# A change to a kernel

A Trainium2 kernel in raw Bass. Each change is traced through the code before it is run; then its result is given, and at the end why.

## The inputs

From the reference program:

~~~python
D_MODEL = 1024
BATCH = 1
SEQ = 256
DEPTH = 2
GRID_W = 64
CTX_LEN = 256
FNET_GROUPS = 4
FNET_GROUP_DIM = 128
FNET_WIDTH = FNET_GROUPS * FNET_GROUP_DIM
NA_HEADS = 8
NA_HEAD_DIM = 64
NA_WIDTH = NA_HEADS * NA_HEAD_DIM
NA_KH = 8
NA_KW = 16
NA_SCALE = NA_HEAD_DIM ** -0.5
MLA_HEADS = 8
MLA_Q_LORA = 256
MLA_KV_LORA = 128
MLA_NOPE_DIM = 64
MLA_ROPE_DIM = 32
MLA_V_DIM = 64
MLA_WIDTH = MLA_HEADS * MLA_V_DIM
MLA_SCALE = (MLA_NOPE_DIM + MLA_ROPE_DIM) ** -0.5
ATTN_BLOCK = 128
ROPE_BASE = 10000.0
N_BRANCH = 3
BRANCH_DIM = 512
FFN_HIDDEN = -(-8 * D_MODEL // (3 * 256)) * 256
NORM_EPS = 1e-5
DEEPNORM_ALPHA = (2 * DEPTH) ** 0.25
DEEPNORM_BETA = (8 * DEPTH) ** -0.25
IN_SIZES = (FNET_WIDTH, NA_WIDTH, NA_WIDTH, NA_WIDTH, MLA_Q_LORA, MLA_KV_LORA, MLA_ROPE_DIM, N_BRANCH * D_MODEL)
IN_DIM = int(sum(IN_SIZES))
IN_OFFSETS = [int(v) for v in np.cumsum(IN_SIZES)[:-1]]
N_MIXERS = 2
N_LAYERS_A = (DEPTH + N_MIXERS - 1) // N_MIXERS
LRU_WIDTH = D_MODEL
def setup_inputs(seed=0):
    out = dict(first_inputs(seed))
    for name, value in second_inputs(seed + 1).items():
        if name != "x":
            out[name + "_2"] = value
    return out
def setup_inputs(seed=0):
    import zlib
    import numpy as np
    out = dict(_drawn_inputs(seed))
    spreads = {}
    factors = {'c_ctx': 3.597,
     'b_mod': 3.173,
     'mla_q_norm_g': 8.0,
     'mla_kv_norm_g': 8.0,
     'w_qr': 4.685,
     'na_rpb': 8.0,
     'norm_mix_g_2': 3.459,
     'lru_b_y_2': 8.0,
     'lru_b_in_2': 6.433,
     'lru_conv_b_2': 5.9,
     'lru_b_a_2': 8.0,
     'lru_b_x_2': 8.0,
     'lru_b_out_2': 22.759,
     'norm_ffn_g_2': 3.703,
     'pool_scale_2': 4.201}
    for name, (base, spread) in spreads.items():
        noise = np.random.default_rng([zlib.crc32(name.encode()), seed]).standard_normal(out[name].shape)
        drawn = base * np.exp(spread * noise) if base else spread * noise
        out[name] = jnp.asarray(drawn.astype(out[name].dtype))
    for name, factor in factors.items():
        out[name] = (out[name] * factor).astype(out[name].dtype)
    return out
~~~

## The kernel

This version passes the check below. Parts that the changes do not touch are left out, as marked.

~~~python
from contextlib import ExitStack
import numpy as np
import concourse.bass as bass
from concourse import mybir
F32 = mybir.dt.float32
F32R = mybir.dt.float32r
ALU = mybir.AluOpType
ACT = mybir.ActivationFunctionType
AX = mybir.AxisListType
P = 128
D = 1024
KT = D // P
SEQ = 256
CTX = 256
TOK = SEQ + CTX
# ... lines 16 to 26 left out
C_ID, C_COS, C_SIN, C_WIN, C_ROT, C_SEL = 0, 128, 384, 640, 704, 736
C_KEEP = 768
# ... lines 29 to 44 left out
def constants():
# ... lines 46 to 50 left out
    for half in range(2):
# ... lines 52 to 61 left out
    t[:, C_SEL:C_SEL + 32] = np.tile(np.eye(32), (4, 1))
# ... lines 63 to 69 left out
    for half in range(2):
        rows = slice(half * P, half * P + P)
        at = C_DFT + 256 + half * SEQ
# ... lines 73 to 77 left out
        for half in range(2):
# ... lines 79 to 87 left out
class Counts:
    def __init__(self, eng, sems, own, dry=False):
        self.eng, self.sems, self.names, self.dry = eng, sems, own, dry
        self.start = {n: 0 for n in sems}
        self.count = {n: 0 for n in own}
        self.turn, self.stride = None, {}
        self.bank = {}
    def s(self, name):
        return self.start[name]
    def value(self, name, value):
        if self.turn is not None and self.stride.get(name):
            assert value > 0, (name, value)
            return self.turn * self.stride[name] + value
        assert value > 0 or self.dry, (name, value)
        return value
    def at(self, name, further=0):
        return self.value(name, self.start[name] + further)
    def own(self, name):
        return self.value(name, self.count[name])
    def up(self, name, by=1):
        assert name in self.names, name
        self.count[name] += by
        return self.sems[name]
OWN = {
    "sp": ["pair0_loaded", "pair1_loaded", "tokens_loaded", "vectors_loaded", "chunk0_loaded", "chunk1_loaded",
           "chunk2_loaded", "chunk3_loaded", "side_loaded", "out_done"],
    "act": ["weight_high", "act_read", "act_done", "x_normed", "modulated", "root_done",
# ... lines 115 to 121 stand in the diff
           "values_done", "features_done", "tokens_done", "squares_summed", "qkv_done", "rotary_done", "x_turned",
           "vectors_turned"],
    "pool": ["pool_done", "gated_done", "square_added"],
}
def build(nc, A, out, const):
    stack = ExitStack()
    offset = [16512]
    def sb(name, shape, dt=F32, at=None):
        size = 4
        for s in shape[1:]:
            size *= s
        if at is None:
            at = offset[0]
            offset[0] += (size + 31) // 32 * 32
        assert at + size <= 229344, (name, at + size)
        return nc.alloc_sbuf_tensor_at(name, list(shape), dt, offset=at)
    X = sb("X", [P, KT, TOK])
# ... lines 139 to 141 left out
    AL = sb("AL", [P, KT, TOK], F32R)
    SH = sb("SH", [P, 4, KT, P], F32R)
    SL = sb("SL", [P, 4, KT, P], F32R)
    RAW = [sb(f"RAW{p}", [P, KT, 2 * P]) for p in range(2)]
    SIDE = sb("SIDE", [P, KT, 512])
    YH_AT = offset[0]
    YH = sb("YH", [P, 4, TOK], F32R)
    YL = sb("YL", [P, 4, TOK], F32R)
    MACC = sb("MACC", [P, KT, TOK])
    VEC = sb("VEC", [P, 4, P])
    MODT = sb("MODT", [P, 4, 48, 3])
    CC = sb("CC", [P, KT, 32])
    CON = sb("CON", [P, C_KEEP])
    ONES = sb("ONES", [P, P])
# ... lines 156 to 161 stand in the diff
    FT = reg("FT", 0, [P, 4, TOK])
    U = reg("U", 2048, [P, 2, 4, 256])
    DFT = reg("DFT", 4096, [P, 1280])
    NQ = reg("NQ", 0, [P, 4, TOK])
    NK = reg("NK", 2048, [P, 4, TOK])
    NV = reg("NV", 4096, [P, 4, 512])
    BIAS = reg("BIAS", 6144, [P, HEADS, 6, GRID_W])
    RPB = reg("RPB", 10240, [P, HEADS, RPB_RUN])
    Q96 = reg("Q96", 0, [P, HEADS, TOK])
    K96 = reg("K96", 4096, [P, HEADS, TOK])
    MV = reg("MV", 8192, [P, 4, 512])
    SQ3 = reg("SQ3", 8192, [P, 3, TOK])
    RT = reg("RT", 9728, [P, 2, TOK])
    CQ = reg("CQ", 11264, [P, 2, TOK])
    CKV = reg("CKV", 12288, [P, TOK])
    KR = reg("KR", 12800, [P, TOK])
    ROPET = reg("ROPET", 10240, [P, 2, 256])
    PR = reg("PR", 10240, [P, 2, TOK])
    PTS = [reg("PTS", 11264, [P, 2, 4, 256]),
           SIDE[:, 0:4, :].rearrange("p a b -> p (a b)").rearrange("p (i j q) -> p i j q", i=2, j=4)]
    GATE = reg("GATE", 11264, [P, 4, TOK])
# ... lines 183 to 188 left out
    SQR = reg("SQR", 11264, [P, 2, TOK])
    MU = reg("MU", 11776, [P, TOK])
    RSTD = reg("RSTD", 12288, [P, TOK])
    VAR = reg("VAR", 12800, [P, TOK])
    NT = reg("NT", 0, [P, 2, TOK])
    A32 = reg("A32", 1024, [P, 2, TOK])
    XIN = nc.alloc_sbuf_tensor_at("XIN", [P, 4, D], F32, offset=16512 + 16384 * 5 + 16384 * 3)
    EARLY1, EARLY2, EARLY3 = (sb(f"EARLY{j + 1}", [P, KT, 512], at=at)
                              for j, at in enumerate((AH_AT, AL_AT, YH_AT)))
    VROWS = reg("VROWS", 8192, [P, 4, P])
# ... lines 199 to 204 left out
    MIX, BT = (MACC[:, 4 * j:4 * j + 4, :].rearrange("p g (t n) -> p g t n", t=2) for j in range(2))
# ... lines 206 to 208 left out
    PS = [stack.enter_context(nc.psum_tensor(f"ps{b}", [P, 512], F32)) for b in range(8)]
    sem = {n: stack.enter_context(nc.semaphore(n)) for names in OWN.values() for n in names}
    Y8H, Y8L = (y[:, :, :].rearrange("p a b -> p (a b)").rearrange("p (k n) -> p k n", k=KT) for y in (YH, YL))
    IDENT = CON[:, C_ID:C_ID + P]
# ... lines 213 to 217 left out
    place, tile_, row_ = {}, 0, 0
# ... lines 219 to 221 left out
        place[name] = (tile_, row_)
# ... lines 223 to 226 left out
    def mod(mat, chunk, v, k=None):
# ... lines 228 to 231 left out
    bmod = [("b_mod", 0), ("b_mod", 48), ("b_mod_2", 0), ("b_mod_2", 48)]
    def rows(w):
        return w.rearrange("(k p) n -> p k n", p=P)
    def gather_flipped(e):
        blocks = MODROW[:, :].rearrange("p (q a r) -> p q a r", q=4, a=4)
        for a in range(4):
            ins = e.matmul(PS[5][32 * a:32 * a + 32, 0:12], CON[:, C_SEL:C_SEL + 32], blocks[:, :, a, 0:3],
                           start=True, stop=True)
        return ins
    class Side:
        def __init__(self, mat, chunk, per_turn=0):
            self.mat, self.chunk, self.per_turn = mat, chunk, per_turn
        def at(self, K):
            return self.chunk if not self.per_turn or K.turn is None else K.turn * self.per_turn + self.chunk
# ... lines 246 to 251 stand in the diff
                e.wait_ge(sem["values_done"], K.at("values_done"))
            src = rows(wmod[self.mat])
# ... lines 254 to 259 stand in the diff
                e.wait_ge(sem["side_added"], K.at("side_added", j))
            for b in (4, 5):
                reader, count = K.bank[b]
                e.wait_ge(sem[reader], K.value(reader, count))
            for k in range(KT):
                g = k % 4
                ins = e.matmul(PS[4][32 * g:32 * g + 32, :], CC[:, k, :], SIDE[:, k, :], start=k < 4, stop=k >= 4)
            ins.then_inc(K.up("side_rows"), 1)
        def flip(self, e, K, j):
            e.wait_ge(sem["side_rows"], K.at("side_rows", j + 1))
            e.transpose(MODROW[:, :], PS[4][:, :]).then_inc(K.up("side_flipped"), 1)
        def pe_turn(self, e, K, j):
            e.wait_ge(sem["side_flipped"], K.at("side_flipped", j + 1))
            gather_flipped(e).then_inc(K.up("side_turned"), 1)
            for b in (4, 5):
                K.bank[b] = ("side_added", K.s("side_added") + j + 1)
        def dve(self, e, K, j):
            e.wait_ge(sem["side_turned"], K.at("side_turned", j + 1))
            c = self.at(K)
            name, first = bmod[self.mat]
            t, r = place[name]
            dyn = K.turn is not None and self.per_turn
            dst = MODT[:, self.mat, bass.ds(4 * c, 4), :] if dyn else MODT[:, self.mat, 4 * c:4 * c + 4, :]
            bias = VEC[:, t, bass.ds(4 * c + (r + first), 4)] if dyn else VEC[:, t, r + first + 4 * c:r + first + 4 * c + 4]
# ... lines 284 to 289 stand in the diff
        func = ACT.Copy
        offs = (0, P, 0, P)
        read = "aaaa"
        rhs = (AH, AL)
        tokens = (0, TOK)
        nxt = None
        loaded = False
        ready = None
        hold = False
        def __init__(self, w=None, cols=None, tokens=None, offs=None, rhs=None, rhs_count=KT, side=None, ready=None,
                     dst=None, func=None, scale=1.0, layer=0, col=0, h0=0, krow=0, kt=None, per_turn=0, tile0=0, b=0,
                     half=0, u=0, first=True, stats=None, mean=True, folded=False, prep=None,
                     by_k=False, late=0):
            self.w, self.cols, self.rhs_count, self.side, self.dst, self.scale = w, cols, rhs_count, side, dst, scale
            self.layer, self.col, self.h0, self.krow, self.per_turn, self.tile0 = layer, col, h0, krow, per_turn, tile0
# ... lines 305 to 321 left out
        def load(self, e, K):
            for p in range(2):
                if K.s("products"):
                    e.wait_ge(sem["weight_low"], K.at("weight_low", 2 * p - 6))
# ... lines 326 to 331 left out
        def split_dve(self, e, K, m):
# ... lines 333 to 335 left out
            e.tensor_tensor(SL[:, m, 0:kt, :], RAW[p][:, 0:kt, o:o + P], SH[:, m, 0:kt, :].bitcast(F32),
                            ALU.subtract).then_inc(K.up("weight_low"), 1)
        def order(self):
            first = 4 if self.by_k else 2 if self.late else 0
# ... lines 340 to 346 left out
        def pe(self, e, K):
# ... lines 348 to 350 left out
            for m, k in self.order():
# ... lines 352 to 356 left out
                if k == 0:
                    e.wait_ge(sem["weight_low"], K.at("weight_low", m - 3))
                    reader, count = K.bank[self.bank0 + m]
                    e.wait_ge(sem[reader], K.value(reader, count))
# ... lines 361 to 367 left out
                ins = e.matmul(ps, SL[:, m, k, :], xh, start=False, stop=k == self.kt - 1)
                if k == self.kt - 1:
                    ins.then_inc(K.up("products"), 1)
# ... lines 371 to 392 left out
        def dve(self, e, K):
            for m in range(4):
                if self.side and m == 0 and (self.by_k or self.hold):
                    self.side.flip(e, K, 0)
                if self.side and m == 3 and not (self.by_k or self.hold):
                    self.side.flip(e, K, 0)
                e.wait_ge(sem["products"], K.at("products", m + 1))
                self.read_dve(e, K, m)
                if m == 3 and self.side:
# ... lines 402 to 407 stand in the diff
            pass
        def read_dve(self, e, K, m):
            pass
    class First:
        def __init__(self, unit):
            self.unit = unit
            unit.loaded = True
        def sp(self, e, K):
            self.unit.load(e, K)
        def pe(self, e, K):
            pass
# ... lines 419 to 422 left out
        def dve(self, e, K):
            for m in range(4):
                self.unit.split_dve(e, K, m)
# ... lines 426 to 431 left out
    class Copied(Columns):
        read = "aaaa"
        def read_act(self, e, K, m):
            c0, c1 = self.wide(m)
            e.activation(self.dst(m), PS[m][:, 0:c1 - c0], self.func, scale=self.scale).then_inc(K.up("act_read"), 1)
# ... lines 437 to 444 left out
    class GeluLru(Gelu):
# ... lines 446 to 449 left out
        def act(self, e, K):
# ... lines 451 to 454 left out
            for k in range(KT):
                e.wait_ge(sem["one_minus_a2"], K.at("one_minus_a2", 4 * (k // 4) + 4))
# ... lines 457 to 464 left out
        def scan(self, e, K, half):
# ... lines 466 to 468 left out
            e.tensor_tensor(GI[:, t, :], GI[:, t, :], LT[:, t, :], ALU.mult).then_inc(K.up("dve_done"), 1)
            e.wait_ge(sem["dve_done"], K.own("dve_done"))
            for k in range(4 * half, 4 * half + 4):
                e.tensor_tensor_scan(XC[:, k, :], LA[:, k, :], GI[:, k, :], 0.0, ALU.mult, ALU.add) \
                    .then_inc(K.up("scanned"), 1)
        def dve(self, e, K):
            for half in range(2):
                t = slice(4 * half, 4 * half + 4)
                e.wait_ge(sem["decay_done"], K.at("decay_done", 4 * half + 4))
                e.tensor_tensor(XR[:, t, 0:SEQ], LA[:, t, :], LA[:, t, :], ALU.mult).then_inc(K.up("dve_done"), 1)
                e.wait_ge(sem["dve_done"], K.own("dve_done"))
                e.scalar_tensor_tensor(out=LT[:, t, :], in0=XR[:, t, 0:SEQ], scalar=1.0, in1=LT[:, t, :], op0=ALU.add,
                                       op1=ALU.mult).then_inc(K.up("one_minus_a2", 4), 4)
            for m in (0, 1):
                self.nxt.split_dve(e, K, m)
            self.scan(e, K, 0)
            for m in (2, 3):
                self.nxt.split_dve(e, K, m)
            self.scan(e, K, 1)
    class Values(Columns):
        read = "aaaa"
        hold = True
        def pe(self, e, K):
            for m in range(4):
                e.wait_ge(sem["weight_low"], K.at("weight_low", m - 3))
            for t in range(4):
                if t == 2 and self.side:
                    self.side.pe_rows(e, K, 0)
                reader, count = K.bank[t]
                e.wait_ge(sem[reader], K.value(reader, count))
                for k in range(KT):
# ... lines 500 to 502 left out
                    ins = e.matmul(PS[t][:, :], xl, SH[:, :, k, :], start=False, stop=k == KT - 1)
                ins.then_inc(K.up("products"), 1)
# ... lines 505 to 515 left out
    class Branch(Columns):
# ... lines 517 to 519 left out
        def read_dve(self, e, K, m):
# ... lines 521 to 524 left out
            if self.b == 0:
                e.tensor_tensor(acc, ps, gate, ALU.mult).then_inc(K.up("dve_read"), 1)
                return
            tmp = HT[:, m % 2, c0:c1]
            e.tensor_tensor(tmp, ps, gate, ALU.mult).then_inc(K.up("dve_read"), 1)
            e.wait_ge(sem["dve_read"], K.own("dve_read"))
            e.tensor_tensor(acc, acc, tmp, ALU.add).then_inc(K.up("dve_done"), 1)
            e.wait_ge(sem["dve_done"], K.own("dve_done"))
            if self.b == 2:
                e.tensor_copy(HH[:, i, c0:c1], acc).then_inc(K.up("dve_done"), 1)
                e.wait_ge(sem["dve_done"], K.own("dve_done"))
                e.tensor_tensor(HL[:, i, c0:c1], acc, HH[:, i, c0:c1].bitcast(F32), ALU.subtract) \
                    .then_inc(K.up("hidden_low"), 1)
    def stats_pool(e, K, first, tokens, mean):
        c0, c1 = tokens
        def total(t):
            e.wait_ge(sem["dve_read"], K.at("dve_read", t % 4 + 1))
# ... lines 542 to 545 left out
            e.tensor_tensor(S1[:, c0:c1], so_far, X[:, t, c0:c1], ALU.add).then_inc(K.up("pool_done"), 1)
        def add_square(t):
            e.wait_ge(sem["tile_squared"], K.at("tile_squared", t + 1 if first else t - 2))
            if t > 1:
                e.wait_ge(sem["square_added"], K.own("square_added"))
            e.tensor_tensor(S2[:, c0:c1], S2[:, c0:c1], SQR[:, t % 2, c0:c1], ALU.add).then_inc(K.up("square_added"), 1)
# ... lines 552 to 557 left out
    class Residual(Columns):
        read = "dddd"
        stats = True
        def read_dve(self, e, K, m):
# ... lines 562 to 565 left out
            for s, c in enumerate(range(c0, c1, SEQ)):
                ins = e.scalar_tensor_tensor(out=X[:, i, c:c + SEQ], in0=PS[m][:, c:c + SEQ], scalar=self.scale(s, i),
                                             in1=X[:, i, c:c + SEQ], op0=ALU.mult, op1=ALU.add)
                ins.then_inc(K.up("dve_read" if c + SEQ == c1 else "dve_done"), 1)
        def dve(self, e, K):
            if self.first and self.stats and K.turn is not None:
                e.wait_ge(sem["pool_done"], K.at("pool_done"))
                e.wait_ge(sem["tile_squared"], K.at("tile_squared"))
            if self.prep:
                self.prep(e, K)
            super().dve(e, K)
# ... lines 577 to 584 left out
            e.wait_ge(sem["dve_read"], K.at("dve_read", m))
# ... lines 586 to 601 left out
                e.wait_ge(sem["dve_read"], K.at("dve_read", m - 1))
# ... lines 603 to 610 left out
            e.tensor_tensor(HT[:, j, c0:c1], PS[m][:, 0:c1 - c0], SG[:, j, c0:c1], ALU.mult).then_inc(K.up("dve_read"), 1)
            e.wait_ge(sem["dve_read"], K.own("dve_read"))
            e.tensor_copy(HH[:, h, c0:c1], HT[:, j, c0:c1]).then_inc(K.up("dve_done"), 1)
            e.wait_ge(sem["dve_done"], K.own("dve_done"))
# ... lines 615 to 628 left out
            e.wait_ge(sem["dve_read"], K.own("dve_read"))
            e.tensor_copy(HH[:, h, 0:SEQ], ht).then_inc(K.up("dve_done"), 1)
            e.wait_ge(sem["dve_done"], K.own("dve_done"))
# ... lines 632 to 643 left out
    class Norm:
# ... lines 645 to 654 left out
        def pe(self, e, K):
# ... lines 656 to 659 left out
            if self.stats:
                c0, c1 = self.tokens
                reader, count = K.bank[6]
# ... lines 663 to 667 left out
        def pe_sums(self, e, K):
# ... lines 669 to 673 left out
                e.wait_ge(sem["dve_done"], K.at("dve_done"))
            for b in (6, 7):
                reader, count = K.bank[b]
# ... lines 677 to 680 left out
            ins = e.matmul(PS[7][:, 0:n], ONES[:, :], S2[:, c0:c1], start=True, stop=whole)
            if self.paired:
# ... lines 683 to 685 left out
                ins = e.matmul(PS[7][:, 0:n], ONES[:, :], SQR[:, 1, n:2 * n], start=False, stop=True)
# ... lines 687 to 703 left out
                e.tensor_scalar(MU[:, c0:c1], PS[6][:, 0:n], 1.0 / D, None, ALU.mult).then_inc(K.up("dve_done"), 1)
                e.wait_ge(sem["dve_done"], K.own("dve_done"))
                e.tensor_tensor(var, MU[:, c0:c1], MU[:, c0:c1], ALU.mult).then_inc(K.up("dve_done"), 1)
                e.wait_ge(sem["dve_done"], K.own("dve_done"))
                e.scalar_tensor_tensor(out=var, in0=PS[7][:, 0:n], scalar=1.0 / D, in1=var, op0=ALU.mult,
                                       op1=ALU.subtract).then_inc(K.up("dve_done"), 1)
                e.wait_ge(sem["dve_done"], K.own("dve_done"))
# ... lines 711 to 720 left out
        def dve(self, e, K):
            c0, c1 = self.tokens
            if self.prep:
                self.prep(e, K)
            if not self.split:
                self.dve_spread(e, K)
            e.wait_ge(sem["dve_done"], K.own("dve_done"))
            def centre(k):
                t = NT[:, k % 2, c0:c1]
                if k >= 2:
                    r = "x_normed" if self.write_x or self.to != "a" else "modulated"
                    e.wait_ge(sem[r], K.at(r, k - 1))
                if self.mean:
                    if k >= 2 or self.split:
                        e.tensor_tensor(t, X[:, k, c0:c1], MU[:, c0:c1], ALU.subtract).then_inc(K.up("dve_done"), 1)
                        e.wait_ge(sem["dve_done"], K.own("dve_done"))
                    e.tensor_tensor(t, t, RSTD[:, c0:c1], ALU.mult).then_inc(K.up("centred"), 1)
                else:
                    e.tensor_tensor(t, X[:, k, c0:c1], RSTD[:, c0:c1], ALU.mult).then_inc(K.up("centred"), 1)
            centre(0)
            for k in range(KT):
                if k + 1 < KT:
                    centre(k + 1)
                if self.to == "a":
                    e.wait_ge(sem["modulated"], K.at("modulated", k + 1))
                    a = A32[:, k % 2, c0:c1]
                    e.tensor_copy(AH[:, k, c0:c1], a).then_inc(K.up("dve_done"), 1)
                    e.wait_ge(sem["dve_done"], K.own("dve_done"))
                    e.tensor_tensor(AL[:, k, c0:c1], a, AH[:, k, c0:c1].bitcast(F32), ALU.subtract) \
                        .then_inc(K.up("input_low"), 1)
# ... lines 751 to 753 left out
                e.wait_ge(sem["dve_read"], K.at("dve_read"))
# ... lines 755 to 763 left out
                e.wait_ge(sem["centred"], K.at("centred", k + 1))
# ... lines 765 to 775 left out
                        e.wait_ge(sem["input_low"], K.at("input_low", k - 1))
# ... lines 777 to 800 left out
        def dve(self, e, K):
            self.norm.dve_spread(e, K)
# ... lines 803 to 808 left out
            e.wait_ge(sem["input_low"], K.at("input_low"))
# ... lines 810 to 817 left out
            e.wait_ge(sem["dve_read"], K.at("dve_read"))
# ... lines 819 to 893 left out
        def dve(self, e, K):
            for s in range(self.streams):
                for gp in range(2):
                    e.wait_ge(sem["branch_high"], K.at("branch_high", 2 * s + gp + 1))
                    y = slice(2 * gp, 2 * gp + 2), slice(s * SEQ, (s + 1) * SEQ)
                    e.tensor_tensor(YL[:, y[0], y[1]], PS[4 + gp][:, :].rearrange("p (g n) -> p g n", g=2),
                                    YH[:, y[0], y[1]].bitcast(F32), ALU.subtract).then_inc(K.up("branch_low"), 1)
# ... lines 901 to 904 left out
        def dve(self, e, K):
            e.wait_ge(sem["rpb_loaded"], K.at("rpb_loaded"))
            e.wait_ge(sem["act_read"], K.at("act_read"))
            for h in range(HEADS):
                base = RPB[:, h, 0:RPB_RUN]
                skew = bass.AP(base.tensor, base.offset + RPB_RUN - 1, [list(base.ap[0]), [-31, 6], [-1, GRID_W]])
                win = CON[:, C_WIN:C_WIN + GRID_W].unsqueeze(1).to_broadcast([P, 6, GRID_W])
                e.tensor_tensor(BIAS[:, h, :, :], skew, win, ALU.min).then_inc(K.up("bias_done"), 1)
    class Attention:
        SCORES = (6, 7, 2, 3)
        TURNED = (5, 1)
# ... lines 916 to 1036 left out
                    e.wait_ge(sem["dve_done"], K.own("dve_done"))
# ... lines 1038 to 1043 left out
                e.wait_ge(sem["dve_done"], K.own("dve_done"))
# ... lines 1045 to 1143 left out
            e.tensor_tensor(SM_ROPE[64:96, 0, :], PS[6][64:96, 0:SEQ], SIN, ALU.mult).then_inc(K.up("dve_done"), 1)
            e.wait_ge(sem["dve_done"], K.own("dve_done"))
            e.tensor_tensor(KR[64:96, 0:SEQ], KR[64:96, 0:SEQ], COS, ALU.mult).then_inc(K.up("dve_done"), 1)
            e.wait_ge(sem["dve_done"], K.own("dve_done"))
# ... lines 1148 to 1151 left out
            e.wait_ge(sem["dve_done"], K.own("dve_done"))
# ... lines 1153 to 1158 left out
            e.wait_ge(sem["dve_done"], K.own("dve_done"))
# ... lines 1160 to 1168 left out
                e.tensor_tensor(t, rotated, sin, ALU.mult).then_inc(K.up("dve_done"), 1)
                e.tensor_tensor(q, q, cos, ALU.mult).then_inc(K.up("dve_done"), 1)
                e.wait_ge(sem["dve_done"], K.own("dve_done"))
# ... lines 1172 to 1192 left out
            e.wait_ge(sem["dve_done"], K.at("dve_done", 1))
# ... lines 1194 to 1196 left out
            e.wait_ge(sem["dve_done"], K.at("dve_done", 1))
            self.vectors(e, K, VECTORS[:13], "constants_loaded")
            for k in range(KT):
                e.wait_ge(sem["dve_read"], K.at("dve_read", k + 1))
                if k >= 2:
                    e.wait_ge(sem["dve_done"], K.at("dve_done", 4 + 2 * k - 3))
# ... lines 1203 to 1206 left out
        def dve(self, e, K):
            e.memset(VROWS[:, :, :], 0.0).then_inc(K.up("dve_done"), 1)
            e.memset(ONES[:, :], 1.0).then_inc(K.up("dve_done"), 1)
            e.memset(SM[:, :], 0.0).then_inc(K.up("dve_done"), 1)
            e.memset(CC[:, :, :], 0.0).then_inc(K.up("dve_done"), 1)
            def add(k):
                if k:
                    e.wait_ge(sem["dve_done"], K.own("dve_done"))
                e.wait_ge(sem["dve_read"], K.at("dve_read", k + 1))
                if k:
                    e.tensor_tensor(S1[:, :], S1[:, :], X[:, k, :], ALU.add).then_inc(K.up("dve_done"), 1)
                else:
                    e.tensor_copy(S1[:, :], X[:, k, :]).then_inc(K.up("dve_done"), 1)
                e.wait_ge(sem["act_done"], K.at("act_done", k + 1))
                square = NT[:, k % 2, :]
                if k:
                    e.tensor_tensor(S2[:, :], S2[:, :], square, ALU.add).then_inc(K.up("dve_done"), 1)
                else:
                    e.tensor_copy(S2[:, :], square).then_inc(K.up("dve_done"), 1)
            for k in range(KT + 1):
                if k < KT:
                    e.wait_ge(sem["x_turned"], K.at("x_turned", k + 1))
                    e.tensor_copy(X[:, k, :], PS[k % 4][:, :]).then_inc(K.up("dve_read"), 1)
                if k:
                    add(k - 1)
            e.wait_ge(sem["vectors_turned"], K.at("vectors_turned", 1))
            e.tensor_copy(VEC[:, :, :], PS[6][:, :].rearrange("p (t r) -> p t r", t=4)).then_inc(K.up("copied_out"), 1)
# ... lines 1234 to 1238 left out
                    e.wait_ge(sem["dve_read"], K.at("dve_read", k - 3))
# ... lines 1240 to 1252 left out
    class EarlySides:
# ... lines 1254 to 1260 left out
        def dve(self, e, K):
            e.wait_ge(sem["copied_out"], K.own("copied_out"))
            name, first = bmod[0]
            t, r = place[name]
            for j in range(4):
                e.wait_ge(sem["side_rows"], K.at("side_rows", j + 1))
                e.transpose(MODROW[:, :], PS[4 + 2 * (j % 2)][:, :]).then_inc(K.up("side_flipped"), 1)
                e.wait_ge(sem["side_turned"], K.at("side_turned", j + 1))
                bias = VEC[:, t, r + first + 4 * j:r + first + 4 * j + 4].unsqueeze(2).to_broadcast([P, 4, 3])
                e.tensor_tensor(MODT[:, 0, 4 * j:4 * j + 4, :], PS[5][:, 0:12].rearrange("p (q v) -> p q v", v=3), bias,
                                ALU.add).then_inc(K.up("side_added"), 1)
        def pe(self, e, K):
# ... lines 1273 to 1276 left out
            def rows_of(j):
                e.wait_ge(sem[f"chunk{j}_loaded"], 16)
                if j >= 2:
                    e.wait_ge(sem["side_flipped"], K.at("side_flipped", j - 1))
                for k in range(KT):
                    g = k % 4
                    ins = e.matmul(PS[4 + 2 * (j % 2)][32 * g:32 * g + 32, :], CC[:, k, :], self.places[j][:, k, :],
# ... lines 1284 to 1289 left out
                e.wait_ge(sem["side_flipped"], K.at("side_flipped", j + 1))
# ... lines 1291 to 1311 left out
        def dve(self, e, K):
            e.wait_ge(sem["products"], K.at("products", -self.products))
            for j, k in enumerate(self.tiles):
                e.wait_ge(sem["gated_done"], K.at("gated_done", j + 1))
                e.tensor_copy(Y8H[:, k, :], XC[:, k, :]).then_inc(K.up("dve_done"), 1)
                e.wait_ge(sem["dve_done"], K.own("dve_done"))
                e.tensor_tensor(Y8L[:, k, :], XC[:, k, :], Y8H[:, k, :].bitcast(F32), ALU.subtract) \
                    .then_inc(K.up("hidden_low"), 1)
# ... lines 1320 to 1332 left out
        def dve(self, e, K):
            if self.tile0 == 0:
                e.memset(XR[:, :, 0:3], 0.0).then_inc(K.up("dve_done"), 1)
            super().dve(e, K)
# ... lines 1337 to 1356 left out
    class Gates(Columns):
# ... lines 1358 to 1360 left out
        def pe(self, e, K):
            for p in range(2):
                for i in range(KT):
# ... lines 1364 to 1366 left out
                    if p == 0:
                        reader, count = K.bank[i]
# ... lines 1369 to 1371 left out
                    for k in range(2):
# ... lines 1373 to 1378 left out
                        ins = e.matmul(PS[i][:, 0:SEQ], sl, Y8H[:, j, :], start=False, stop=k == 1)
# ... lines 1380 to 1382 left out
        def act(self, e, K):
            for p in range(2):
                for i in range(KT):
                    e.wait_ge(sem["products"], K.at("products", KT * p + i + 1))
                    e.activation((GI if p else LA)[:, i, :], PS[i][:, 0:SEQ], ACT.Sigmoid,
                                 bias=vec("lru_b_x_2" if p else "lru_b_a_2", i)).then_inc(K.up("act_read"), 1)
# ... lines 1389 to 1397 left out
        def dve(self, e, K):
            for m in range(4):
                self.nxt.split_dve(e, K, m)
    class PoolMix(Residual):
# ... lines 1402 to 1405 left out
        def pe(self, e, K):
            for b in (4, 5, 6, 7):
                reader, count = K.bank[b]
                e.wait_ge(sem[reader], K.value(reader, count))
            e.wait_ge(sem["constants_loaded"], K.at("constants_loaded"))
            def features(g):
                p = g // 2
                e.wait_ge(sem["weight_low"], K.at("weight_low", 2 * p - 2))
                e.wait_ge(sem["input_low"], K.at("input_low", 2 * g + 2 - KT))
                for t in range(2):
                    ps = PS[4 + g][:, 256 * t:256 * t + 256]
                    for k in range(2):
# ... lines 1418 to 1421 left out
                        ins = e.matmul(ps, xh, wl, start=False, stop=k == 1)
                ins.then_inc(K.up("features_done"), 1)
            def tokens(g):
                reader, count = K.bank[g]
                e.wait_ge(sem[reader], K.value(reader, count))
                e.wait_ge(sem["features_copied"], K.at("features_copied", g + 1))
                for j in range(2):
                    ps = PS[g][:, 256 * j:256 * j + 256]
                    e.matmul(ps, BT[:, g, 0, j * P:(j + 1) * P], MIX[:, g, 0, :], start=True, stop=False)
                    ins = e.matmul(ps[:, P:SEQ], BT[:, g, 1, j * P:(j + 1) * P], MIX[:, g, 1, P:SEQ], start=False,
                                   stop=True)
                ins.then_inc(K.up("products"), 1)
# ... lines 1434 to 1447 left out
        def read_dve(self, e, K, m):
            for j in range(2):
                i = 2 * m + j
                e.scalar_tensor_tensor(out=X[:, i, 0:SEQ], in0=PS[m][:, 256 * j:256 * j + 256], scalar=self.scale(0, i),
                                       in1=X[:, i, 0:SEQ], op0=ALU.mult, op1=ALU.add) \
                    .then_inc(K.up("dve_read" if j else "dve_done"), 1)
        def read_act(self, e, K, m):
            to = S2[:, :] if m == 0 else SQR[:, m % 2, :]
            e.wait_ge(sem["dve_read"], K.at("dve_read", m + 1))
# ... lines 1457 to 1462 left out
        def pool(self, e, K):
            for m in range(1, 3):
# ... lines 1465 to 1467 left out
                e.tensor_tensor(S2[:, :], S2[:, :], SQR[:, m % 2, :], ALU.add).then_inc(K.up("square_added"), 1)
    class Finish:
        def pool(self, e, K):
            pass
        def pe(self, e, K):
            for b in range(4):
                reader, count = K.bank[b]
                e.wait_ge(sem[reader], K.value(reader, count))
            e.wait_ge(sem["x_normed"], K.at("x_normed"))
            for t in range(2):
                for half in range(2):
                    for j in range(4):
                        ins = e.transpose(PS[2 * t + half][:, j * P:(j + 1) * P],
                                          OUTT[:, 4 * half + j, t * P:(t + 1) * P], IDENT)
                    ins.then_inc(K.up("x_turned"), 1)
        def dve(self, e, K):
            for n in range(0, 4, 2):
                e.wait_ge(sem["x_turned"], K.at("x_turned", n + 1))
                e.tensor_copy(OUTS[:, n // 2, 0:512], PS[n][:, :]).then_inc(K.up("copied_out"), 1)
# ... lines 1487 to 1497 left out
    class LruConst:
# ... lines 1499 to 1501 left out
        def dve(self, e, K):
            lam = vec("lru_lambda_2", 0, 8)
            w, z, y, q, m = (DER[:, j, :] for j in (8, 9, 10, 11, 5))
            def st(ins):
                ins.then_inc(K.up("dve_done"), 1)
                e.wait_ge(sem["dve_done"], K.own("dve_done"))
            st(e.tensor_scalar(w, lam, -1.0, None, ALU.mult))
            e.tensor_tensor(w, w, lam, ALU.max).then_inc(K.up("lambda_done"), 1)
            e.wait_ge(sem["silu_done"], K.at("silu_done", 1))
            st(e.tensor_scalar(z, w, 2.0, None, ALU.add))
            st(e.reciprocal(z, z))
            st(e.tensor_tensor(z, z, w, ALU.mult))
            st(e.tensor_tensor(y, z, z, ALU.mult))
            st(e.memset(q, 1.0 / 17))
            for n in (15, 13, 11, 9, 7, 5, 3, 1):
                st(e.tensor_tensor(q, q, y, ALU.mult))
                st(e.tensor_scalar(q, q, 1.0 / n, None, ALU.add))
            st(e.tensor_tensor(z, z, q, ALU.mult))
            st(e.tensor_scalar(m, lam, 0.0, None, ALU.min))
            st(e.scalar_tensor_tensor(out=z, in0=z, scalar=-2.0, in1=m, op0=ALU.mult, op1=ALU.add))
            st(e.tensor_scalar(DER[:, 6, :], z, 8.0, None, ALU.mult))
            e.tensor_scalar(DER[:, 7, :], z, -8.0, None, ALU.mult).then_inc(K.up("lambda_done"), 1)
            e.wait_ge(sem["lambda_done"], K.own("lambda_done"))
# ... lines 1525 to 1527 left out
    def prep_ln(gname, bname, row, alpha, mat, chunk_sc, streams):
        def f(e, K):
            e.tensor_scalar(DER[:, 0, :], vec(gname, row, 8), alpha, None, ALU.mult).then_inc(K.up("dve_done"), 1)
            e.tensor_scalar(DER[:, 1, :], vec(bname, row, 8), alpha, None, ALU.mult).then_inc(K.up("dve_done"), 1)
            if mat is not None:
                e.wait_ge(sem["side_added"], K.own("side_added"))
# ... lines 1534 to 1537 left out
    def prep_gain(mat, chunk, streams):
        def f(e, K):
            e.wait_ge(sem["side_added"], K.own("side_added"))
            for s in range(streams):
                e.tensor_scalar(DER[:, 4 + s, :], mod(mat, chunk, s), 1.0, None, ALU.add).then_inc(K.up("dve_done"), 1)
                e.wait_ge(sem["dve_done"], K.own("dve_done"))
        return f
    def prep_rms(gname, row, mat, chunk_sc):
        def f(e, K):
            e.wait_ge(sem["side_added"], K.own("side_added"))
            e.scalar_tensor_tensor(out=DER[:, 2, :], in0=mod(mat, chunk_sc, 2), scalar=1.0,
                                   in1=vec(gname, row, 8), op0=ALU.add, op1=ALU.mult).then_inc(K.up("dve_done"), 1)
            e.wait_ge(sem["dve_done"], K.own("dve_done"))
        return f
    def prep_pool(e, K):
        e.wait_ge(sem["side_added"], K.own("side_added"))
        e.tensor_tensor(DER[:, 3, :], mod(3, 2, 2), vec("pool_scale_2", 0, 8), ALU.mult).then_inc(K.up("dve_done"), 1)
        e.wait_ge(sem["dve_done"], K.own("dve_done"))
    seq = []
    wi = [A["w_in"][l] for l in range(2)]
# ... lines 1558 to 1565 stand in the diff
    def next_side(it):
        s = next(it, None)
        return Side(*s) if s else None
    seq.append(Start())
    for l in range(2):
        N = TOK if l == 0 else SEQ
        streams = N // SEQ
        tok = (0, N)
        it = sides(l)
        if l == 0:
            norm = Norm(tokens=tok, g=lambda k: DER[:, 0, k:k + 1], b=lambda k: DER[:, 1, k:k + 1], split=True,
# ... lines 1577 to 1580 left out
        seq.append(Copied(w=wi[l], cols=(0, 256), tokens=tok, side=next_side(it), ready=("input_low", True), by_k=True,
                          dst=lambda m, N=N: FT[:, m, 0:N]))
        if l == 0:
            first_unit = seq[-1]
        def merge(b, between=()):
            for half in range(2):
                g0 = 2464 + b * D + half * 512
                seq.append(Copied(w=wi[l], cols=(g0, g0 + 256), tokens=tok, side=next_side(it), func=ACT.Sigmoid,
                                  dst=lambda m, N=N: GATE[:, m, 0:N]))
# ... lines 1590 to 1594 left out
        seq.append(Copied(w=wi[l], cols=(512, 768), tokens=tok, side=next_side(it), scale=NA_SCALE,
                          dst=lambda m, N=N: NQ[:, m, 0:N]))
# ... lines 1597 to 1602 left out
        small = Compressed(w=wi[l], cols=(2048, 2304), offs=(0, P, 0, 64), tokens=tok,
                       dst=lambda m, N=N: (CQ[:, 0, 0:N], CQ[:, 1, 0:N], CKV[:, :], KR[:, :])[m])
# ... lines 1605 to 1611 left out
        for half in range(2):
            seq.append(Residual(w=A["w_out"][l], cols=(half * 512, half * 512 + 256), tokens=tok, rhs=(HH, HL),
                                ready=("hidden_low", True), late=4 if half == 0 else 0, side=next_side(it), tile0=4 * half, first=half == 0,
                                scale=lambda s, i: DER[:, 4 + s, i:i + 1], prep=prep_gain(l, 2, streams) if half == 0 else None))
        seq.append(Norm(tokens=tok, g=lambda k: DER[:, 0, k:k + 1], b=lambda k: DER[:, 1, k:k + 1],
                        sc=lambda s, k: DER[:, 2 + s, k:k + 1], sh=lambda s, k, l=l: mod(l, 3, s, k),
                        prep=prep_ln("ln1_g", "ln1_b", 8 * l, ALPHA, l, 4, streams)))
        assert next(it, None) is None, "a modulation chunk has no place"
        def down(krow, kt, half, per, side, last):
            return Down(w=A["w_ffn_down"][l], cols=(half * 512, half * 512 + 256), tokens=tok, krow=krow, kt=kt,
# ... lines 1622 to 1633 stand in the diff
                        sc=lambda s, k: DER[:, 2 + s, k:k + 1], sh=lambda s, k: mod(1, 0, s, k),
                        to=None if final else "a", stats=final,
                        prep=prep_ln("ln2_g", "ln2_b", 8 * l, 1.0 if final else ALPHA, None if final else 1, 1, 2)))
    lat = (0, SEQ)
    def rms(gname, row, mat, chunk, **kw):
        return Norm(tokens=lat, mean=False, write_x=False, eps=RMS_EPS, sc=lambda s, k: DER[:, 2, k:k + 1],
                    sh=lambda s, k: mod(mat, chunk, 2, k), prep=prep_rms(gname, row, mat, chunk + 1), **kw)
    def mlp(layer):
        w1, w2 = A["ffn_w1_2"][layer], A["ffn_w2_2"][layer]
        def part(base, per, first, last=False):
            units = [UpSquared(by_k=first and u == 0, w=w1, cols=(base * P + 512 * u, base * P + 512 * u + 256), per_turn=per * P, h0=4 * u,
                               ready=("input_low", True)) for u in range(2)]
            units += [Down(w=w2, cols=(half * 512, half * 512 + 256), tokens=lat, krow=base, kt=8, per_turn=per,
                           tile0=4 * half, first=half == 0, stats=last, mean=False, rhs_count=8,
# ... lines 1648 to 1661 left out
    seq += [Residual(w=A["lru_w_out_2"][0], cols=(half * 512, half * 512 + 256), tokens=lat, tile0=4 * half,
                     first=half == 0, mean=False, folded=half == 0, rhs=(Y8H, Y8L), ready=("hidden_low", True),
# ... lines 1664 to 1709 left out
def write_programs(groups, sems, nc, stack):
    starts, strides, banks = count_signals(groups, sems)
    def program(engine, eng):
        K = Counts(eng, sems, OWN[engine])
        for gi, (turns, sections) in enumerate(groups):
# ... lines 1715 to 1719 left out
            elif any(stride[n] for n in K.names):
                if engine == "pe":
                    for b, (reader, v) in sorted(banks[gi].items()):
                        if v > begin[reader]:
                            before, count = K.bank[b]
                            if before != reader or v - stride[reader] < count:
                                eng.wait_ge(sems[before], count)
# ... lines 1727 to 1770 left out
~~~

## The check

Each version is built for the chip and then run in the instruction-level simulator with its race detector on. The run must end, and the outputs must be finite and agree with the reference within bounds. A version can fail by a data race, a semaphore race, a deadlock, NaN or inf, wrong values, a read of memory that it has not written, or a refusal by the build. The simulator fills memory that was never written with NaN and refuses most reads of bytes that still belong to an earlier tile.

## Change 1, to the kernel above

~~~diff
--- before.py
+++ after.py
@@ -115,7 +115,7 @@
             "exp_done", "turned_copied", "branch_high", "features_copied", "queries_copied", "constants_loaded",
             "rpb_loaded", "latent_w_loaded", "silu_done", "last_squared", "normed_squared", "decay_done",
             "tap_done", "tile_squared"],
-    "dve": ["weight_low", "dve_read", "side_flipped", "side_added", "dve_done", "centred", "input_low", "one_minus_a2", "scanned",
+    "dve": ["weight_low", "dve_read", "side_summed", "side_flipped", "side_added", "dve_done", "centred", "input_low", "one_minus_a2", "scanned",
             "max_done", "probs_ready", "branch_low", "keys_copied", "hidden_low", "var_done",
             "rotary_copied", "rotated_done", "lambda_done", "bias_done", "latent_normed", "copied_out"],
     "pe": ["products", "squares_added", "side_rows", "side_turned", "sums_done", "scores_done", "probs_turned",
@@ -156,6 +156,7 @@
     MODROW = sb("MODROW", [P, 512])
     DER = sb("DER", [P, 12, KT])
     SM = sb("SM", [P, 16])
+    SIDESUM = sb("SIDESUM", [P, 16])
     REG = offset[0]
     def reg(name, at, shape, dt=F32):
         return sb(name, shape, dt, at=REG + 4 * at)
@@ -246,6 +247,8 @@
         def sp(self, e, K, j):
             if K.s("side_rows") + j:
                 e.wait_ge(sem["side_rows"], K.at("side_rows", j))
+            if K.s("side_summed"):
+                e.wait_ge(sem["side_summed"], K.at("side_summed"))
             if K.s("qkv_done"):
                 e.wait_ge(sem["qkv_done"], K.at("qkv_done"))
             if K.s("values_done"):
@@ -254,6 +257,8 @@
             c = self.at(K)
             s = src[:, :, c * 512:(c + 1) * 512] if K.turn is None or not self.per_turn else src[:, :, bass.ds(c * 512, 512)]
             e.dma_start(SIDE[:, :, :], s).then_inc(K.up("side_loaded", 16), 16)
+        def sums(self, e, K, m):
+            pass
         def pe_rows(self, e, K, j):
             e.wait_ge(sem["side_loaded"], K.at("side_loaded", 16 * (j + 1)))
             if K.s("side_added") + j:
@@ -284,6 +289,47 @@
             ps = PS[5][:, 0:12].rearrange("p (q v) -> p q v", v=3)
             e.tensor_tensor(dst, ps, bias.unsqueeze(2).to_broadcast([P, 4, 3]), ALU.add) \
                 .then_inc(K.up("side_added"), 1)
+    class SideOnDve(Side):
+        V = 2
+        PARTS = {1: range(0, 5), 2: range(5, KT)}
+        def pe_rows(self, e, K, j):
+            pass
+        def sums(self, e, K, m):
+            for k in self.PARTS.get(m, ()):
+                v = CC[:, k, self.V:self.V + 1]
+                if k == 0:
+                    e.wait_ge(sem["side_loaded"], K.at("side_loaded", 16))
+                    e.tensor_scalar(MODROW[:, :], SIDE[:, k, :], v, None, ALU.mult).then_inc(K.up("dve_done"), 1)
+                    continue
+                e.wait_ge(sem["dve_done"], K.own("dve_done"))
+                last = k == KT - 1
+                e.scalar_tensor_tensor(out=MODROW[:, :], in0=SIDE[:, k, :], scalar=v, in1=MODROW[:, :], op0=ALU.mult,
+                                       op1=ALU.add).then_inc(K.up("side_summed" if last else "dve_done"), 1)
+        def flip(self, e, K, j):
+            e.wait_ge(sem["side_summed"], K.own("side_summed"))
+            e.transpose(VAR[:, :], MODROW[:, :]).then_inc(K.up("dve_done"), 1)
+            e.wait_ge(sem["dve_done"], K.own("dve_done"))
+            e.tensor_reduce(SIDESUM[:, :], VAR[:, :].rearrange("p (b i) -> p b i", i=32), AX.X, ALU.add) \
+                .then_inc(K.up("side_flipped"), 1)
+        def pe_turn(self, e, K, j):
+            reader, count = K.bank[5]
+            e.wait_ge(sem[reader], K.value(reader, count))
+            e.wait_ge(sem["side_flipped"], K.at("side_flipped", j + 1))
+            blocks = SIDESUM[:, :].rearrange("p (q a) -> p q a", a=4)
+            for a in range(4):
+                ins = e.matmul(PS[5][32 * a:32 * a + 32, 0:4], CON[:, C_SEL:C_SEL + 32], blocks[:, :, a],
+                               start=True, stop=True)
+            ins.then_inc(K.up("side_turned"), 1)
+            K.bank[5] = ("side_added", K.s("side_added") + j + 1)
+        def dve(self, e, K, j):
+            e.wait_ge(sem["side_turned"], K.at("side_turned", j + 1))
+            c = self.at(K)
+            name, first = bmod[self.mat]
+            t, r = place[name]
+            dyn = K.turn is not None and self.per_turn
+            dst = MODT[:, self.mat, bass.ds(4 * c, 4), self.V] if dyn else MODT[:, self.mat, 4 * c:4 * c + 4, self.V]
+            bias = VEC[:, t, bass.ds(4 * c + (r + first), 4)] if dyn else VEC[:, t, r + first + 4 * c:r + first + 4 * c + 4]
+            e.tensor_tensor(dst, PS[5][:, 0:4], bias, ALU.add).then_inc(K.up("side_added"), 1)
     class Unit:
         kt = KT
         bank0 = 0
@@ -402,6 +448,8 @@
                     self.side.dve(e, K, 0)
                 if self.nxt:
                     self.nxt.split_dve(e, K, m)
+                if self.side:
+                    self.side.sums(e, K, m)
         def pool(self, e, K):
             pass
         def read_act(self, e, K, m):
@@ -1558,8 +1606,8 @@
     def sides(layer):
         return iter(SIDES[layer])
     SIDES = {
-        0: [(0, c) for c in range(4, 12)] + [(2, c) for c in range(4)],
-        1: [(2, c) for c in range(9, 12)] + [(3, c) for c in range(9)],
+        0: [(0, c) for c in range(4, 12)] + [(1, c) for c in range(4)],
+        1: [(1, c) for c in range(8, 12)] + [(2, c) for c in range(1, 9)],
     }
     def up_gated(l, tokens, col, h0, per, side, by_k=False):
         return UpGated(by_k=by_k, layer=l, tokens=tokens, col=col, h0=h0, per_turn=per, side=side, ready=("input_low", True))
@@ -1622,12 +1670,12 @@
                         rhs_count=kt, per_turn=per, side=side, tile0=4 * half, first=half == 0, stats=last, late=0 if half else 2,
                         scale=lambda s, i: DER[:, 4 + s, i:i + 1],
                         prep=prep_gain(l, 5, streams) if half == 0 else None)
-        hosted = [(2, c) for c in range(4, 9)] if l == 0 else [(3, 9), (3, 10), (3, 11)]
-        hosted = [Side(*c) for c in hosted] + [None] * (5 - len(hosted))
+        hosted = [(1, c) for c in range(4, 8)] if l == 0 else [(2, 9), (2, 10), (2, 11)]
+        hosted = [Side(*c) for c in hosted] + ([SideOnDve(2, 0)] if l == 0 else [None] * 2)
         seq += [up_gated(l, tok, 2048 + 256 * u, 2 * u, 0, hosted[u], by_k=u == 0) for u in range(3)]
         seq += [down(16, 6, half, 0, hosted[3 + half], False) for half in range(2)]
-        body = [up_gated(l, tok, 256 * u, 2 * u, 1024, Side(1, u, 6) if l == 0 else None) for u in range(4)]
-        body += [down(0, 8, half, 8, Side(1, 4 + half, 6) if l == 0 else None, True) for half in range(2)]
+        body = [up_gated(l, tok, 256 * u, 2 * u, 1024, SideOnDve(3, u, 6) if l == 0 else None) for u in range(4)]
+        body += [down(0, 8, half, 8, SideOnDve(3, 4 + half, 6) if l == 0 else None, True) for half in range(2)]
         seq.append(("loop", 2, body))
         final = l == 1
         seq.append(Norm(tokens=tok, g=lambda k: DER[:, 0, k:k + 1], b=lambda k: DER[:, 1, k:k + 1],
~~~

### Trace

1. Hunks in order.
 - `OWN["dve"]` gains `side_summed`.
 - `SIDESUM` [P,16] is added before `REG`.
 - `Side.sp` gains a wait on `side_summed`. An empty `Side.sums` is added.
 - `SideOnDve` is new. It touches SIDE, CC, MODROW, VAR, SIDESUM, PS[5], MODT column 2, and `dve_done`, `side_summed`, `side_flipped`, `side_turned`, `side_added`.
 - `Unit.dve` calls `sums` after `split_dve`.
 - `SIDES`, `hosted` and the loop body move matrices and chunks.

2. Space. From 16512: X, AH, AL, SH, SL, the RAW pair, SIDE, the Y pair and MACC are nine blocks of 16384, reaching 163968. VEC 2048, MODT 2304, CC 1024, CON 3072 and ONES 512 reach 172928. MODROW 2048, DER 384, SM 64 and SIDESUM 64 put `REG` at 175488. The highest fixed end among printed regions is word 13312 (VAR, KR, GATE), so 175488 + 53248 = 228736, below 229344. `RPB` would need `RPB_RUN` above 403 to overflow; its skew reads 5·31 + 63 + 1 = 219 words. XIN at 16512 + 8·16384 is MACC, which lies before the insertion. Space holds.

3. Chunk coverage. Layer 0 consumes 8 + 4 = 12 sides and layer 1 consumes 4 + 8 = 12, the same lengths as before, so `assert next(it, None) is None` keeps its count. Matrix 1 gets 0–3, hosted 4–7, then 8–11. Matrix 2 gets 0, then 1–8, then 9–11. Matrix 3 gets `K.turn * 6 + chunk`, which is 0..5 then 6..11. Nothing is missing.

4. Is any matrix-1 value read before it exists? A modulation part of 8 tiles is two side chunks. The norm ending layer 0 reads parts 0 and 1, chunks 0–3, placed before it. `prep_gain(l, 2, ...)` of layer 1 needs 4 and 5, hosted in layer 0. `prep_ln(..., 4, ...)` needs 8 and 9, the first sides of layer 1. Part 5 (10, 11) follows them. All are written first.

5. Arithmetic. With i the row within group a, `transpose` works on 32×32 blocks as the Trainium skill's VectorE page states: VAR[32a+r, 32b+i] = MODROW[32a+i, 32b+r]. The reduce gives SIDESUM[32a+r, b], the sum over group a of column 32b+r. The matmul with `np.tile(np.eye(32), (4, 1))` sums the four groups; `blocks[:, :, a]` selects b = 4q+a. Output row 32a+r, column q is chunk column 128q+32a+r, exactly the tile layout of MODT. First trip q=0, a=0 takes b=0; last q=3, a=3 takes b=15. The values are right.

6. Is V = 2 the right column? `Side` puts row v of CC's 32 columns into MODT[..., v]. The printed readers of matrices 2 and 3 are `mod(mat, chunk, 2, k)`, `mod(mat, chunk_sc, 2)` and `mod(3, 2, 2)`. Columns 0 and 1 are no longer written for matrix 3 and for chunk 0 of matrix 2. `prep_gain` would read them only if called with matrix 2 or 3, and the printed calls use l. Some scales of the second program are left out, so this remains a small doubt.

7. Sums on DVE. m=1 runs k=0..4; m=2 runs k=5..7; m=3 flips before its product wait. k=0 waits `side_loaded` +16, then writes MODROW. Each later k waits `K.own("dve_done")`, so the read of MODROW follows its write. k=7 raises `side_summed`, on which `flip` waits. The transpose raises `dve_done`, waited on before the reduce. All same-engine dependencies have semaphores. Every SideOnDve sits in a unit with `by_k` false, so the early flip at m=0 does not apply. `hosted[4]` is the second down, also not by_k.

8. Who last read MODROW when k=0 overwrites it? The previous `Side` let PE read it in `gather_flipped`, and DVE waited on `side_turned` in `Side.dve` before the next unit. After a SideOnDve the reader is the transpose, already waited on. SIDESUM is read by PE and DVE waits on `side_turned` before finishing that unit. Both close.

9. Is SIDE reloaded too early? The first SideOnDve load waits `side_rows` of the preceding Side. Later loads wait `K.at("side_summed")`: with one sum before the loop, the first body unit waits for 1, the sixth for 6, and turn 1's first for 6+1 = 7. The first Side after the loop waits for 13. Since the sum itself waited on `side_loaded`, two loads never share the semaphore in flight. The CC read is ordered because PE read CC before raising `side_rows`, and DVE waited on that in earlier sides through `Side.flip`.

10. VAR as scratch lies at words 12800..13312. SQR ends at 12288 and GATE and KR belong to the mixer phases. HT, SG, HH, HL, S1 and S2 have their addresses in left-out lines; nothing printed places them over VAR. Norm writes VAR on DVE after the loop, and its earlier VAR readers precede the FFN.

11. PSUM. `pe_turn` waits bank 5's recorded reader, then writes 0:4; DVE reads after `side_turned`, and the bank is recorded under `side_added`. Loop entry: v = begin+6, v − stride = begin, equal to the recorded count, so turn 0 asks begin and turn 1 begin+6, both reached. Bank 4 keeps an older count; in turn 1 it would ask old+6 ≤ begin+6, reached, so no hang arises. The fp32 operands and the [P,4] shapes (MODT step 3, PS[5], bias) agree.

12. Could DVE and PE cycle? The flip sits where the old one sat, after product 3; its new needs are only `side_loaded`, which SP issues on already completed sums. Extra `dve_done` counts enter through `K.at` and `K.own`, computed from the same sections. No cycle shows.

13. Weighing: no printed line gives a certain fault. The riskiest new access is the VAR write during the FFN; next is the reload of SIDE, closed by `e.wait_ge(sem["side_summed"], K.at("side_summed"))`. VAR's reuse is closed in the printed lines by the `dve_done` wait and by its range beyond SQR. The forecast is a pass, with residual doubt over the left-out addresses and scales.

Verdict before the run: it passes the check (chance of passing: 86 in 100).

### Result

The version passed the check. It also gave the right result on a Trainium2 chip.

## Why change 1 passed

A near version failed with a data race:

~~~text
RaceCondition: Single-core race (core 0)
WRITE(SIDE_56) without proper synchronization with prior op WRITE(SIDE_56) that updates side_loaded to 368, but this WRITE only waited on side_loaded >= 352. Both are SDMA packets (numbered per (queue, engine) ring, over the whole run, in the order their producers registered them): prior is packets on HWDGE queue of SP (qSPDynamicHW) engines 0,1,2,3,4,5,6,7,8,9,10,11,12,13,14,15 (#100 on engine 0); current is packets on HWDGE queue of SP (qSPDynamicHW) engines 0,1,2,3,4,5,6,7,8,9,10,11,12,13,14,15 (#103 on engine 0): same ring (engine 0), but no packet from #100 up to (not including) #103 carr [cut]
[cut]
~~~

From that version to this one:

~~~diff
--- before.py
+++ after.py
@@ -1608,5 +1608,5 @@
     SIDES = {
         0: [(0, c) for c in range(4, 12)] + [(1, c) for c in range(4)],
-        1: [(1, c) for c in range(9, 12)] + [(2, c) for c in range(9)],
+        1: [(1, c) for c in range(8, 12)] + [(2, c) for c in range(1, 9)],
     }
     def up_gated(l, tokens, col, h0, per, side, by_k=False):
@@ -1671,6 +1671,6 @@
                         scale=lambda s, i: DER[:, 4 + s, i:i + 1],
                         prep=prep_gain(l, 5, streams) if half == 0 else None)
-        hosted = [(1, c) for c in range(4, 9)] if l == 0 else [(2, 9), (2, 10), (2, 11)]
-        hosted = [Side(*c) for c in hosted] + [None] * (5 - len(hosted))
+        hosted = [(1, c) for c in range(4, 8)] if l == 0 else [(2, 9), (2, 10), (2, 11)]
+        hosted = [Side(*c) for c in hosted] + ([SideOnDve(2, 0)] if l == 0 else [None] * 2)
         seq += [up_gated(l, tok, 2048 + 256 * u, 2 * u, 0, hosted[u], by_k=u == 0) for u in range(3)]
         seq += [down(16, 6, half, 0, hosted[3 + half], False) for half in range(2)]
~~~

The place most easily broken is the reload of SIDE when the loop comes round. `SideOnDve` raises no `side_rows`, so only `Side.sp` can hold the next DMA, by `e.wait_ge(sem["side_summed"], K.at("side_summed"))`. That line stands under `if K.s("side_summed"):`, a test made once, when the loop body is written.

Here `SideOnDve(2, 0)` runs before the loop, so the start count is 1. The wait is emitted for the first body unit and asks for 1 in the first turn and 6 + 1 = 7 in the second, which is the last sum of the first turn.

In the near version all five hosted sides were plain `Side`. The count at loop entry was 0, and the first body unit got no such wait in either turn. The message fits exactly: 12 + 5 + 6 = 23 loads bring `side_loaded` to 23 × 16 = 368, and load 24 opens the second turn. The highest `side_loaded` its waits implied was 352, load 22, reached through the sum that the sixth unit's load waited on. Load 24 could overwrite SIDE while load 23 was landing.

The deciding rule comes from the code: the guard tests the static start count. That DMAs on one queue are not ordered is stated by the Trainium skill's page on DMA, and the message agrees.

The trace in hindsight. The forecast was right. Step 9 decided it: its values 1, 6, 7 and 13 recount correctly. It did not quote the guard `if K.s("side_summed")`, on which the 1 and the 7 depend; its "With one sum before the loop" is the fact that opens the guard. Step 13 put VAR first and the SIDE reload second, while the near version broke at the reload. Steps 6 and 10 rested partly on left-out lines: the readers of columns 0 and 1, and the addresses of HT, SG and the other scratch. The simulator pass settles both doubts for the simulator, and the right result on the chip agrees.

To carry over. When a wait in a generated loop body stands under a build-time test of a semaphore's start count, check that the count is above zero at loop entry. If it is zero, the first unit of every later turn also lacks the wait on the previous turn's last reader.
